# A change to a kernel

A Trainium2 kernel in raw Bass. Each change is traced through the code before it is run; then its result is given, and at the end why.

## The inputs

From the reference program:

~~~python
D_MODEL = 1024
BATCH = 1
SEQ = 256
DEPTH = 1
GRID_W = 64
EPS = 1e-6
GLA_HEADS = 4
GLA_DK = 64
GLA_DV = 128
GLA_RANK = 16
GLA_NORMALIZER = 16.0
GLA_CHUNK = 64
ATT_HEADS = 8
ATT_KV_HEADS = 2
ATT_DH = 64
Q_BLOCK = 128
ROPE_THETA = 10000.0
N_EXPERTS = 32
TOP_K = 4
D_FF = D_MODEL
SWIGLU_ALPHA = 1.702
SWIGLU_LIMIT = 7.0
EXPERT_BLOCK = 256
GLA_QK = GLA_HEADS * GLA_DK
GLA_V = GLA_HEADS * GLA_DV
ATT_Q = ATT_HEADS * ATT_DH
ATT_KV = ATT_KV_HEADS * ATT_DH
D_MIX = GLA_V + ATT_Q
IN_SPLITS = (GLA_QK, GLA_QK, GLA_V, GLA_V, GLA_RANK, GLA_RANK, ATT_Q, ATT_KV, ATT_KV)
D_IN = GLA_QK * 2 + GLA_V * 2 + GLA_RANK * 2 + ATT_Q + ATT_KV * 2
kernel_name = "hybrid_gla_axialgqa_moe_encoder"
_drawn_inputs = setup_inputs
def setup_inputs(seed: int = 0) -> dict:
    key = jax.random.key(seed)
    ks = jax.random.split(key, 20)
    f32 = jnp.float32
    L = DEPTH
    def nrm(k, shape, scale):
        return jax.random.normal(k, shape, f32) * scale
    def gain(k, shape):
        return 1.0 + 0.05 * jax.random.normal(k, shape, f32)
    return {
        "x": nrm(ks[0], (BATCH, SEQ, D_MODEL), 1.0),
        "mix_norm_g": gain(ks[1], (L, D_MODEL)),
        "w_in": nrm(ks[2], (L, D_MODEL, D_IN), D_MODEL ** -0.5),
        "w_gate_f": nrm(ks[3], (L, GLA_RANK, GLA_QK), GLA_RANK ** -0.5),
        "b_gate_f": nrm(ks[4], (L, GLA_QK), 0.1),
        "w_gate_b": nrm(ks[5], (L, GLA_RANK, GLA_QK), GLA_RANK ** -0.5),
        "b_gate_b": nrm(ks[6], (L, GLA_QK), 0.1),
        "gla_head_g": gain(ks[7], (L, GLA_DV)),
        "q_norm_g": gain(ks[8], (L, ATT_DH)),
        "k_norm_g": gain(ks[9], (L, ATT_DH)),
        "w_out": nrm(ks[10], (L, D_MIX, D_MODEL), D_MIX ** -0.5),
        "ffn_norm_g": gain(ks[11], (L, D_MODEL)),
        "w_router": nrm(ks[12], (L, D_MODEL, N_EXPERTS), D_MODEL ** -0.5),
        "b_router": nrm(ks[13], (L, N_EXPERTS), 0.01),
        "w1": nrm(ks[14], (L, N_EXPERTS, D_MODEL, 2 * D_FF), D_MODEL ** -0.5),
        "b1": nrm(ks[15], (L, N_EXPERTS, 2 * D_FF), 0.02),
        "w2": nrm(ks[16], (L, N_EXPERTS, D_FF, D_MODEL), D_FF ** -0.5),
        "b2": nrm(ks[17], (L, N_EXPERTS, D_MODEL), 0.02),
        "final_norm_g": gain(ks[18], (D_MODEL,)),
    }
def setup_inputs(seed=0):
    import zlib
    import numpy as np
    out = dict(_drawn_inputs(seed))
    spreads = {}
    factors = {'q_norm_g': 4.03, 'k_norm_g': 3.393, 'b1': 5.42, 'b2': 6.244}
    for name, (base, spread) in spreads.items():
        noise = np.random.default_rng([zlib.crc32(name.encode()), seed]).standard_normal(out[name].shape)
        drawn = base * np.exp(spread * noise) if base else spread * noise
        out[name] = __import__('jax').numpy.asarray(drawn.astype(out[name].dtype))
    for name, factor in factors.items():
        out[name] = (out[name] * factor).astype(out[name].dtype)
    return out
~~~

## The kernel

This version passes the check below. Parts that the changes do not touch are left out, as marked.

~~~python
from contextlib import ExitStack
import numpy as np
import concourse.bass as bass
from concourse import mybir
F32 = mybir.dt.float32
I32 = mybir.dt.int32
U32 = mybir.dt.uint32
BF16 = mybir.dt.bfloat16
ALU = mybir.AluOpType
ACT = mybir.ActivationFunctionType
AX = mybir.AxisListType
P = 128
SEQ = 256
TILES = SEQ // P
D = 1024
KD = D // P
EPS = 1e-6
GRID_W = 64
GLA_HEADS, DK, DV, RANK, CHUNK = 4, 64, 128, 16, 64
GLA_NORMALIZER = 16.0
CHUNKS = SEQ // CHUNK
HEADS, KV_HEADS, DH = 8, 2, 64
ROPE_THETA = 10000.0
EXPERTS, TOP_K, FF = 32, 4, 1024
ALPHA, LIMIT = 1.702, 7.0
GLA_QK, GLA_V, ATT_Q, ATT_KV = GLA_HEADS * DK, GLA_HEADS * DV, HEADS * DH, KV_HEADS * DH
C_GQ = 0
C_GK = C_GQ + GLA_QK
C_GV = C_GK + GLA_QK
C_GR = C_GV + GLA_V
C_ZG = C_GR + GLA_V
C_AQ = C_ZG + 2 * RANK
C_AK = C_AQ + ATT_Q
C_AV = C_AK + ATT_KV
D_IN = C_AV + ATT_KV
CAP = 64
GROUPS = P // CAP
ROUNDS = SEQ // CAP
FG = FF // GROUPS
SUB = FG // P
SLOTS = 16
SLOT = 2048
B1_ROWS = (32, 64)
FIN_G_ROW = 96
WORK = 14080
EARLY = 4
FIRST = SLOTS + EARLY
W1_CHUNKS = KD
W2_CHUNKS = SUB
PER_EXPERT = W1_CHUNKS + W2_CHUNKS
UNROLL = 4
PER_BODY = UNROLL * PER_EXPERT
assert PER_BODY % SLOTS == 0 and EXPERTS % UNROLL == 0 and GROUPS * 1024 == SLOT
LOADS_PER_BODY = PER_BODY // SLOTS
TABLE = ROUNDS * EXPERTS + UNROLL
ATT_PAIRS = HEADS // KV_HEADS
PARTS = 3
def shape_constants():
    p = np.arange(P)
    ident = np.eye(P)
    iota = np.tile(np.arange(CAP), (P, GROUPS))
    before = (p[:, None] < p[None, :]) * 1.0
    ones = np.ones((P, P))
    keep = np.tile((np.arange(2 * SEQ) % CHUNK != 0) * 1.0, (P, 1))
    half = DH // 4
    inv = ROPE_THETA ** (-np.arange(half, dtype=np.float32) / np.float32(half))
    token = np.arange(TILES)[None, :] * P + p[:, None]
    ang = np.stack([token // GRID_W, token % GRID_W], -1)[..., None].astype(np.float32) * inv.astype(np.float32)
    cos = np.cos(ang.astype(np.float32))
    sin = np.sin(ang.astype(np.float32))
    cos = np.stack([cos, cos], 3).reshape(P, TILES * DH)
    sin = np.stack([-sin, sin], 3).reshape(P, TILES * DH)
    return {
        "c_keep": [ident, iota, before, ones],
        "c_front": [keep, cos, sin],
    }
def encoder_layer(nc, x, w_in, w_out, w_router, w1, b1, w2, b2, gate_w, columns, rows, final_g,
                  c_keep, c_front, later, split, out):
    ctx = ExitStack()
    with ctx:
        def sb(name, shape, dt=F32):
            return ctx.enter_context(nc.sbuf_tensor(name, shape, dt))[tuple(slice(None) for _ in shape)]
        def sem(name):
            return ctx.enter_context(nc.semaphore(name))
        ring = sb("ring", [P, SLOTS * SLOT])
        h = sb("h", [P, TILES, D])
        tok = sb("tok", [P, TILES, D])
        ckeep = sb("ckeep", [P, 4 * P])
        ident, iota, before, ones = (ckeep[:, i * P:(i + 1) * P] for i in range(4))
        biases = sb("biases", [P, D])
        b2_sb = biases[0:EXPERTS, :]
        b1_sb = [biases[r:r + GROUPS, :] for r in B1_ROWS]
        split_sb = sb("split_sb", [P, P])
        wr_sb = sb("wr_sb", [P, KD, EXPERTS])
        col = sb("col", [P, 2 * KD + 4])
        mix_g, ffn_g, gate_b = col[:, 0:KD], col[:, KD:2 * KD], col[:, 2 * KD:2 * KD + 4]
        later_sb = sb("later_sb", [P, CHUNK], I32)
        stat = sb("stat", [P, 144])
        extra = sb("extra", [1, 4], I32)
        fin_g = biases[FIN_G_ROW:FIN_G_ROW + 1, :]
        work = sb("work", [P, WORK])
        class Carve:
            def __init__(self, base, start=0):
                self.base, self.at = base, start
            def __call__(self, *shape):
                n = int(np.prod(shape))
                piece = self.base[:, self.at:self.at + n]
                self.at += n
                if len(shape) == 2:
                    piece = piece.rearrange("p (a b) -> p a b", b=shape[1])
                elif len(shape) == 3:
                    piece = piece.rearrange("p (a b c) -> p a b c", b=shape[1], c=shape[2])
                return piece
        front = Carve(work)
        turned = front(KD, SEQ)
        gqk = front(2, 2 * SEQ)
        zg = front(SEQ)
        wg = front(4 * P)
        cfront = front(2 * SEQ + 2 * TILES * DH)
        keep = cfront[:, 0:2 * SEQ]
        cos = cfront[:, 2 * SEQ:2 * SEQ + TILES * DH].rearrange("p (t d) -> p t d", d=DH)
        sin = cfront[:, 2 * SEQ + TILES * DH:2 * SEQ + 2 * TILES * DH].rearrange("p (t d) -> p t d", d=DH)
        QK = ATT_Q + ATT_KV
        at_raw = front.at
        raw = front(TILES, QK)
        at_rot = front.at
        rot = front(TILES, QK)
        swp = front(TILES, QK)
        tab = front(2, 2, TILES * DH)
        qkT = front(5, SEQ)
        av = front(TILES, ATT_KV)
        gv = front(TILES, GLA_V)
        at_sg = front.at
        sg = front(TILES, GLA_V)
        att2 = front(2, 2 * SEQ)
        row = front(2 * DH + DV + EXPERTS)
        q_g, k_g, head_g, router_b = row[:, 0:DH], row[:, DH:2 * DH], row[:, 2 * DH:2 * DH + DV], row[:, 2 * DH + DV:]
        assert front.at <= WORK
        reuse = Carve(work, at_raw)
        att01 = reuse(2, 2 * SEQ)
        reuse = Carve(work, at_sg)
        diag = reuse(SEQ)
        rms = reuse(SEQ)
        reuse = Carve(work, at_rot)
        prob = reuse(2, 2 * SEQ)
        probT = reuse(2, 2 * SEQ)
        mix = [att01[:, 0, :], att01[:, 1, :], att2[:, 0, :], att2[:, 1, :]]
        scratch = Carve(ring, 10 * SLOT)
        gA, gM, gB, gX = (scratch(4, SEQ) for _ in range(4))
        decayed = Carve(ring, KD * D_IN)
        kk = decayed(4, 7, CHUNK)
        assert decayed.at <= 10 * SLOT
        w_in_sb = ring[:, 0:KD * D_IN].rearrange("p (k n) -> p k n", n=D_IN)
        w_out_att = ring[:, 12 * SLOT:14 * SLOT].rearrange("p (k n) -> p k n", n=D)
        w_out_gla = ring[:, 14 * SLOT:16 * SLOT].rearrange("p (k n) -> p k n", n=D)
        early = [work[:, KD * SEQ + i * SLOT:KD * SEQ + (i + 1) * SLOT] for i in range(EARLY)]
        back = Carve(work)
        logit = back(TILES, EXPERTS)
        top = back(TILES, 8)
        topi = back(TILES * 8)
        topf = back(TILES, 8)
        chosen = back(TILES, EXPERTS)
        weight = back(TILES, EXPERTS)
        rank = back(TILES, EXPERTS)
        rank_t = back(TILES, TABLE)
        gate_t = back(TILES, TABLE)
        onehot = back(TILES * CAP // 2).bitcast(BF16).rearrange("p (t c) -> p t c", c=CAP)
        gated = back(TILES, P)
        at_gatedT = back.at
        gatedT = back(TILES, P)
        xg = back(KD * CAP)
        assert back.at <= KD * SEQ
        reuse = Carve(work, at_gatedT)
        hit = reuse(TILES, TOP_K * EXPERTS)
        back = Carve(work, KD * SEQ + EARLY * SLOT)
        at_glu = back.at
        glu = back(FG)
        lin = back(FG)
        sig = back(FG)
        hidT = back(SUB, P)
        part0 = back(TILES * D // 2).bitcast(BF16).rearrange("p (t d) -> p t d", d=D)
        gateT = back(SEQ)
        res = back(D // GROUPS)
        reuse = Carve(work, at_glu)
        left = reuse(TILES, D)
        assert back.at <= WORK
        parts12 = tok.bitcast(BF16).rearrange("p t (i d) -> p t i d", i=PARTS - 1)
        parts = [[part0[:, t, :]] + [parts12[:, t, i, :] for i in range(PARTS - 1)] for t in range(TILES)]
        bank = [ctx.enter_context(nc.psum_tensor(f"bank{i}", [P, 512], F32))[:, :] for i in range(8)]
        names = """x0_in x1_in ident_in col_in const_in w_out_att_in w_out_gla_in fin_g_in fin_g_ps stored
            sq_done var_done rstd_done xT_ps xT_v xT_a diag_done rms_ps rms_sb pass1 pass2 pass3
            zg_sb gqk_sb raw_sb raw_sq hss_done hvar_done hrstd_done tab_done rope_done wr_done
            gates_ps gates_sb gabs gln arg_done exp_done gla_ready kk_done
            gv_sb gr_sig swish_ps sg_done qkT_ps qkT_sb
            score_ps nmax_done prob_done prob_normed probT_ps probT_a probT_v attT_ps attT_sb att_used
            backward_ps mix_ps mix_a mix_done ogla_ps ogla_sq ogla_var ogla_rstd ogla_sb
            glaT_ps glaT_v glaT_a h_ps h_done hsq var2 rstd2 hT_ps hT_v hT_a
            n2_done part0 left1 part1 part2
            logit_ps top_done wexp_done chosen_done rank_ps count_ps tables_done gateT_ps gateT_sb extra_done
            onehot_ready gathered xg_ready glu_ready sig_ready hid_ready combined
            gated_ready gatedT_ps gatedT_sb hidT_ps hidT_sb res_ready chunk_used
            y_done y_gained ysq ysum var3 rstd3 fin_a fin_v
            act_step dve_step pool_step""".split()
        S = type("Semaphores", (), {n: sem(n) for n in names})
        win_in = [sem(f"win_in{k}") for k in range(KD)]
        slot_in = [sem(f"slot_in{s}") for s in range(SLOTS)]
        early_in = [sem(f"early_in{s}") for s in range(EARLY)]
        b1_in = [sem(f"b1_in{i}") for i in range(2)]
        Y = (0, 1, 3, 4)
        block = ctx.enter_context(nc.Block())
        def slot_of(c):
            return (c - EARLY) % SLOTS
        def slot(s):
            return ring[:, s * SLOT:(s + 1) * SLOT]
        def by_half(chunk):
            return chunk.rearrange("p (j n) -> p j n", n=D)
        @block.sync
        def _(sp):
            sp.dma_start(h[:, 0, :], x[0:P, :]).then_inc(S.x0_in, 16)
            sp.dma_start(ckeep, c_keep).then_inc(S.ident_in, 16)
            sp.dma_start(h[:, 1, :], x[P:SEQ, :]).then_inc(S.x1_in, 16)
            sp.dma_start(col, columns).then_inc(S.col_in, 16)
            for k in range(KD):
                sp.dma_start(w_in_sb[:, k, :], w_in[k * P:(k + 1) * P, :]).then_inc(win_in[k], 16)
                if k == 2:
                    sp.dma_start(cfront, c_front).then_inc(S.const_in, 16)
                    sp.dma_start(row, rows).then_inc(S.const_in, 16)
                    sp.dma_start(wg[0:2 * RANK, :], gate_w).then_inc(S.const_in, 16)
            sp.dma_start(later_sb, later).then_inc(S.const_in, 16)
            sp.dma_start(wr_sb, w_router.rearrange("p (k e) -> p k e", e=EXPERTS)).then_inc(S.const_in, 16)
            for r in B1_ROWS:
                sp.dma_start(split_sb[r:r + GROUPS, :], split).then_inc(S.const_in, 16)
            sp.dma_start(b2_sb, b2).then_inc(S.const_in, 16)
            sp.dma_start(fin_g, final_g).then_inc(S.fin_g_in, 16)
            def load_b1(n, e):
                sp.dma_start(b1_sb[n % 2].rearrange("j (g f) -> j g f", g=2),
                             b1[e].rearrange("(g j f) -> j g f", g=2, j=GROUPS)).then_inc(b1_in[n % 2], 16)
            load_b1(0, 0)
            load_b1(1, 1)
            for kv in range(KV_HEADS):
                sp.dma_start(w_out_att[kv * DH:(kv + 1) * DH, :, :],
                             w_out[GLA_V + kv * 4 * DH:GLA_V + (kv + 1) * 4 * DH, :].rearrange("(b p) n -> p b n", p=DH))\
                    .then_inc(S.w_out_att_in, 16)
            sp.dma_start(w_out_gla, w_out[0:GLA_V, :].rearrange("(k p) n -> p k n", p=P)).then_inc(S.w_out_gla_in, 16)
            def load(to, loaded, e, r):
                if r < W1_CHUNKS:
                    sp.dma_start(to, w1[e, r * P:(r + 1) * P, :]).then_inc(loaded, 16)
                else:
                    s = r - W1_CHUNKS
                    sp.dma_start(by_half(to), w2[e].rearrange("(j s p) n -> s p j n", j=GROUPS, p=P)[s]).then_inc(loaded, 16)
            def first_ring(s):
                load(slot(s), slot_in[s], s // PER_EXPERT, s % PER_EXPERT)
            def load_early(i):
                load(early[i], early_in[i], (SLOTS + i) // PER_EXPERT, (SLOTS + i) % PER_EXPERT)
            for s in range(9):
                sp.wait_ge(S.pass3, min(KD, ((s + 1) * SLOT - 1) // D_IN + 1))
                first_ring(s)
            sp.wait_ge(S.kk_done, 1)
            load_early(0)
            sp.wait_ge(S.mix_ps, 2)
            for s in range(9, 12):
                first_ring(s)
            sp.wait_ge(S.attT_ps, ATT_PAIRS)
            for i in range(1, EARLY):
                load_early(i)
            sp.wait_ge(S.att_used, 1)
            for s in range(12, 14):
                first_ring(s)
            sp.wait_ge(S.h_ps, TILES)
            for s in range(14, SLOTS):
                first_ring(s)
            sp.wait_ge(S.extra_done, 1)
            rounds = sp.value_load(extra[0:1, 0:1], min_val=0, max_val=ROUNDS - 1)
            def refill(it, used, e):
                c = SLOTS + used
                q, r = divmod(c, PER_EXPERT)
                if r == 0:
                    sp.wait_ge(S.chunk_used, it * PER_BODY + ((q - 2) * PER_EXPERT + W1_CHUNKS))
                    load_b1(q, e)
                sp.wait_ge(S.chunk_used, it * PER_BODY + (used + 1))
                load(slot(slot_of(c)), slot_in[slot_of(c)], e, r)
            for c in range(FIRST, FIRST + SLOTS):
                q, r = divmod(c, PER_EXPERT)
                sp.wait_ge(S.chunk_used, c - FIRST + 1)
                if r == 0:
                    sp.wait_ge(S.chunk_used, (q - 2) * PER_EXPERT + W1_CHUNKS)
                    load_b1(q, q)
                load(slot(slot_of(c)), slot_in[slot_of(c)], q, r)
            bodies = EXPERTS // UNROLL
            with sp.Fori(0, rounds * bodies + (bodies - 1)) as it:
                for used in range(FIRST, FIRST + PER_BODY):
                    refill(it, used, (it * UNROLL + (SLOTS + used) // PER_EXPERT) % EXPERTS)
            last = rounds * bodies + (bodies - 1)
            for used in range(FIRST, PER_BODY - SLOTS):
                refill(last, used, EXPERTS - UNROLL + (SLOTS + used) // PER_EXPERT)
            for t in range(TILES):
                for nb in range(2):
                    cols = slice(nb * 512, (nb + 1) * 512)
                    sp.wait_ge((S.fin_a, S.fin_v)[nb], t + 1)
                    sp.dma_start(out[t * P:(t + 1) * P, cols], tok[:, t, cols]).then_inc(S.stored, 16)
            sp.wait_ge(S.stored, 16 * 2 * TILES)
        @block.gpsimd
        def _(pool):
            minus_half = stat[:, 64:96]
            pool.memset(minus_half, -0.5).then_inc(S.pool_step, 1)
            pool.wait_ge(S.pool_step, 1)
            def rsqrt(to, of, n):
                return pool.tensor_tensor(to, of, minus_half[:, 0:n], ALU.pow)
            for t in range(TILES):
                pool.wait_ge(S.var_done, t + 1)
                rsqrt(stat[:, 4 + t:5 + t], stat[:, 2 + t:3 + t], 1).then_inc(S.rstd_done, 1)
            pool.wait_ge(S.const_in, 16 * 8)
            pool.wait_ge(S.col_in, 16)
            pool.tensor_tensor(wr_sb, wr_sb, ffn_g.rearrange("p (k o) -> p k o", o=1).broadcast_to([P, KD, EXPERTS]), ALU.mult)\
                .then_inc(S.wr_done, 1)
            pool.wait_ge(S.hvar_done, 1)
            rsqrt(stat[:, 28:48], stat[:, 8:28], 20).then_inc(S.hrstd_done, 1)
            pool.wait_ge(S.swish_ps, TILES)
            sg8 = sg.rearrange("p t (h d) -> p (t h) d", d=DV)
            pool.tensor_tensor(sg8, sg8, head_g.rearrange("p (o d) -> p o d", o=1).broadcast_to([P, TILES * GLA_HEADS, DV]),
                               ALU.mult).then_inc(S.sg_done, 1)
            pool.wait_ge(S.ogla_var, 1)
            rsqrt(stat[:, 56:64], stat[:, 48:56], 8).then_inc(S.ogla_rstd, 1)
            for t in range(TILES):
                pool.wait_ge(S.var2, t + 1)
                rsqrt(stat[:, 4 + t:5 + t], stat[:, 2 + t:3 + t], 1).then_inc(S.rstd2, 1)
                if t == 0:
                    pool.wait_ge(S.n2_done, 1)
                    pool.wait_ge(S.part0, 1)
                    pool.tensor_tensor(left[:, 0, :], tok[:, 0, :], parts[0][0], ALU.subtract).then_inc(S.left1, 1)
            for t in range(TILES):
                pool.wait_ge(S.part1, t + 1)
                pool.tensor_tensor(parts[t][2], left[:, t, :], parts[t][1], ALU.subtract).then_inc(S.part2, 1)
            for t in range(TILES):
                pool.wait_ge(S.var3, t + 1)
                rsqrt(stat[:, 4 + t:5 + t], stat[:, 2 + t:3 + t], 1).then_inc(S.rstd3, 1)
        @block.scalar
        def _(act):
            act.wait_ge(S.x0_in, 16)
            nc.scalar.activation(rot.rearrange("p a b -> p (a b)")[:, 0:D], h[:, 0, :], ACT.Square,
                                 accum_out=stat[:, 0:1]).then_inc(S.sq_done, 1)
            act.wait_ge(S.col_in, 16)
            for k in (2, 3, 6, 7):
                act.wait_ge(S.xT_ps, k // 2 + 1)
                nc.scalar.activation(turned[:, k, :], bank[7][:, (k % 2) * SEQ:(k % 2 + 1) * SEQ], ACT.Copy,
                                     scale=mix_g[:, k:k + 1]).then_inc(S.xT_a, 1)
            act.wait_ge(S.rms_ps, 1)
            nc.scalar.activation(rms, bank[6][:, 0:SEQ], ACT.Copy).then_inc(S.rms_sb, 1)
            act.wait_ge(S.rstd_done, TILES)
            act.wait_ge(S.pass1, 1)
            for t in range(TILES):
                inv = stat[:, 4 + t:5 + t]
                nc.scalar.activation(raw[:, t, 0:ATT_Q].rearrange("p (b k d) -> p k b d", k=KV_HEADS, d=DH),
                                     bank[3 + t][:, :].rearrange("p (k b d) -> p k b d", k=KV_HEADS, d=DH), ACT.Copy,
                                     scale=inv).then_inc(S.raw_sb, 1)
            for t in range(TILES):
                inv = stat[:, 4 + t:5 + t]
                nc.scalar.activation(raw[:, t, ATT_Q:QK], bank[5][:, t * SEQ:t * SEQ + ATT_KV], ACT.Copy,
                                     scale=inv).then_inc(S.raw_sb, 1)
                nc.scalar.activation(av[:, t, :], bank[5][:, t * SEQ + ATT_KV:(t + 1) * SEQ], ACT.Copy,
                                     scale=inv).then_inc(S.raw_sb, 1)
            act.wait_ge(S.gates_sb, 1)
            nc.scalar.activation(gA, gM, ACT.Abs).then_inc(S.gabs, 1)
            act.wait_ge(S.gabs, 1)
            nc.scalar.activation(gA, gA, ACT.Exp, scale=-1.0).then_inc(S.gabs, 1)
            act.wait_ge(S.gabs, 2)
            nc.scalar.activation(gA, gA, ACT.Ln, bias=1.0).then_inc(S.gln, 1)
            act.wait_ge(S.raw_sb, 3 * TILES)
            nc.scalar.activation(rot, raw, ACT.Square).then_inc(S.raw_sq, 1)
            act.wait_ge(S.arg_done, 1)
            nc.scalar.activation(gX, gA, ACT.Exp, scale=1.0 / GLA_NORMALIZER).then_inc(S.exp_done, 1)
            act.wait_ge(S.exp_done, 1)
            nc.scalar.activation(gA, gA, ACT.Exp, scale=-1.0 / GLA_NORMALIZER).then_inc(S.exp_done, 1)
            act.wait_ge(S.arg_done, 2)
            nc.scalar.activation(gB, gB, ACT.Exp, scale=1.0 / GLA_NORMALIZER).then_inc(S.exp_done, 1)
            nc.scalar.activation(gM, gM, ACT.Exp, scale=1.0 / GLA_NORMALIZER).then_inc(S.exp_done, 1)
            act.wait_ge(S.pass2, KD)
# ... lines 378 to 382 left out
            def weights_out(i):
                act.wait_ge(S.probT_ps, i + 1)
                if i >= 1:
                    act.wait_ge(S.attT_ps, i)
                nc.scalar.activation(probT[:, 0, :], bank[6][:, :], ACT.Copy).then_inc(S.probT_a, 1)
            def gla_scores(pair):
                act.wait_ge(S.mix_ps, pair + 1)
                nc.scalar.activation(mix[2 * pair], bank[3][:, :], ACT.Copy).then_inc(S.mix_a, 1)
# ... lines 391 to 435 left out
            def expert(n):
                act.wait_ge(S.glu_ready, n + 1)
                nc.scalar.activation(sig, glu, ACT.Sigmoid, scale=ALPHA).then_inc(S.sig_ready, 1)
                act.wait_ge(S.hidT_ps, n + 1)
                nc.scalar.activation(hidT, bank[5][:, :].rearrange("p (s q) -> p s q", q=P), ACT.Copy)\
                    .then_inc(S.hidT_sb, 1)
                act.wait_ge(S.gatedT_ps, n + 1)
                nc.scalar.activation(gatedT, bank[7][:, 0:SEQ].rearrange("p (t q) -> p t q", q=P), ACT.Copy)\
                    .then_inc(S.gatedT_sb, 1)
                act.wait_ge(S.chunk_used, (n + 1) * PER_EXPERT)
                nc.scalar.activation(res, bank[2][:, :], ACT.Copy).then_inc(S.res_ready, 1)
            for n in range(UNROLL):
                expert(n)
            bodies = EXPERTS // UNROLL
            act.wait_ge(S.extra_done, 1)
            rounds = act.value_load(extra[0:1, 0:1], min_val=0, max_val=ROUNDS - 1)
            with act.Fori(1, rounds * bodies + bodies) as it:
                for q in range(UNROLL):
                    expert(it * UNROLL + q)
            for t in range(TILES):
                for nb in range(2):
# ... lines 457 to 464 left out
        def _(dve):
            steps = [0]
            def step(ins):
                steps[0] += 1
                ins.then_inc(S.dve_step, 1)
                dve.wait_ge(S.dve_step, steps[0])
            def mean_eps(out_, in_, n):
                return nc.vector.tensor_scalar(out_, in_, 1.0 / n, EPS, ALU.mult, ALU.add)
            dve.wait_ge(S.x1_in, 16)
            step(nc.vector.scalar_tensor_tensor(swp.rearrange("p a b -> p (a b)")[:, 0:D], h[:, 1, :], 1.0, h[:, 1, :],
# ... lines 475 to 514 left out
            NH = HEADS + KV_HEADS
# ... lines 516 to 522 left out
            def chunked(buf, direction):
                return buf[:, 2 * direction:2 * direction + 2, :].rearrange("p g (c i) -> p (g c) i", i=CHUNK)
            mid = (CHUNK // 2 - 1, CHUNK // 2)
            edge = (CHUNK - 1, 0)
# ... lines 527 to 558 left out
            def pairs(buf, d):
                return buf[:, 2 * d:2 * d + 2, :].rearrange("p g t -> p (g t)")
            dve.wait_ge(S.exp_done, 4)
            for d in range(2):
# ... lines 563 to 578 left out
            def carry(d, to, of, c):
                return nc.vector.tensor_tensor(kk[:, 2 * d:2 * d + 2, to, :], kk[:, 2 * d:2 * d + 2, of, :],
                                               dec4[:, d, :, c:c + 1].broadcast_to([P, 2, CHUNK]), ALU.mult)
            carry(0, 1, 0, 1)
# ... lines 583 to 592 left out
            def row_maxima(i):
                dve.wait_ge(S.score_ps, i + 1)
                nm = stat[:, 96 + 4 * i:100 + 4 * i]
                for kv in range(KV_HEADS):
                    last = nc.vector.tensor_reduce(nm[:, 2 * kv:2 * kv + 2],
                                                   bank[(5, 2)[kv]][:, :].rearrange("p (t s) -> p t s", s=SEQ), AX.X, ALU.max)
                step(last)
                nc.vector.tensor_scalar(nm, nm, -1.0, None, ALU.mult).then_inc(S.nmax_done, 1)
            def normalise(i):
                dve.wait_ge(S.prob_done, 4 * i + 4)
                sums = stat[:, 112 + 4 * i:116 + 4 * i]
                step(nc.vector.reciprocal(sums, sums))
                for kv in range(KV_HEADS):
                    for t in range(TILES):
                        w = prob[:, kv, t * SEQ:(t + 1) * SEQ]
                        last = nc.vector.tensor_scalar(w, w, sums[:, 2 * kv + t:2 * kv + t + 1], None, ALU.mult)
                last.then_inc(S.prob_normed, 1)
            def weights_out(i):
                dve.wait_ge(S.probT_ps, i + 1)
                if i >= 1:
                    dve.wait_ge(S.attT_ps, i)
                nc.vector.tensor_copy(probT[:, 1, :], bank[7][:, :]).then_inc(S.probT_v, 1)
# ... lines 615 to 731 left out
            def gather_mask(n):
                for t in range(TILES):
                    last = nc.vector.tensor_scalar(onehot[:, t, :], iota[:, 0:CAP], rank_t[:, t, bass.ds(n, 1)], None,
                                                   ALU.is_equal)
                last.then_inc(S.onehot_ready, 1)
            def gathered_out(n):
                dve.wait_ge(S.gathered, n + 1)
                nc.vector.tensor_tensor(xg.rearrange("p (k c) -> p k c", c=CAP), bank[6][:, :].rearrange("p (k c) -> p k c", c=CAP),
                                        ffn_g.rearrange("p (k o) -> p k o", o=1).broadcast_to([P, KD, CAP]), ALU.mult)\
                    .then_inc(S.xg_ready, 1)
            def expert(n):
                dve.wait_ge(S.gatedT_ps, n)
                for t in range(TILES):
                    last = nc.vector.tensor_scalar(gated[:, t, :], iota, rank_t[:, t, bass.ds(n, 1)],
                                                   gate_t[:, t, bass.ds(n, 1)], ALU.is_equal, ALU.mult)
                last.then_inc(S.gated_ready, 1)
                dve.wait_ge(S.gathered, n + 1)
                gather_mask(n + 1)
                dve.wait_ge(S.chunk_used, n * PER_EXPERT + W1_CHUNKS)
                nc.vector.tensor_scalar(glu, bank[2][:, :], LIMIT, None, ALU.min).then_inc(S.glu_ready, 1)
                nc.vector.tensor_scalar(lin, bank[5][:, :], LIMIT, -LIMIT, ALU.min, ALU.max).then_inc(S.dve_step, 1)
                dve.wait_ge(S.dve_step, n * 2 + (base + 1))
                nc.vector.scalar_tensor_tensor(lin, lin, 1.0, glu, ALU.add, ALU.mult).then_inc(S.dve_step, 1)
                dve.wait_ge(S.dve_step, n * 2 + (base + 2))
                dve.wait_ge(S.sig_ready, n + 1)
                nc.vector.tensor_tensor(lin, lin, sig, ALU.mult).then_inc(S.hid_ready, 1)
                gathered_out(n + 1)
# ... lines 759 to 763 left out
            base = steps[0]
            for n in range(UNROLL):
                expert(n)
            bodies = EXPERTS // UNROLL
            dve.wait_ge(S.extra_done, 1)
            rounds = dve.value_load(extra[0:1, 0:1], min_val=0, max_val=ROUNDS - 1)
            with dve.Fori(1, rounds * bodies + bodies) as it:
                for q in range(UNROLL):
                    expert(it * UNROLL + q)
            for t in range(TILES):
                dve.wait_ge(S.combined, rounds * (TILES * EXPERTS) + (TILES * (EXPERTS - 1) + t + 1))
                for nb in range(2):
                    nc.vector.tensor_tensor(h[:, t, nb * 512:(nb + 1) * 512], bank[Y[2 * t + nb]][:, :],
# ... lines 777 to 796 left out
        def _(pe):
# ... lines 798 to 809 left out
            def xT(k, t=None):
                return turned[:, k, :] if t is None else turned[:, k, t * P:(t + 1) * P]
            for k in range(KD):
                pe.wait_ge(win_in[k], 16)
                pe.wait_ge((S.xT_v, S.xT_a)[k // 2 % 2], 2 * (k // 4) + k % 2 + 1)
                a, z = k == 0, k == KD - 1
                def put(o, l, r, first):
                    return mm(o, l, r, start=a and first, stop=z, skip_group_check=True)
                w = w_in_sb[:, k, :]
                put(bank[2][0:2 * RANK, 0:SEQ], w[:, C_ZG:C_AQ], xT(k), True)
# ... lines 820 to 832 left out
            def gates():
                pe.wait_ge(S.zg_sb, 1)
                pe.wait_ge(S.gqk_sb, 2)
                pe.wait_ge(S.const_in, 16 * 8)
                for g in range(4):
                    last = mm(bank[g // 2][:, (g % 2) * SEQ:(g % 2 + 1) * SEQ], wg[0:2 * RANK, g * P:(g + 1) * P],
                              zg[0:2 * RANK, :], start=True, stop=True)
                last.then_inc(S.gates_ps, 1)
# ... lines 841 to 847 left out
            def turn_qk():
                pe.wait_ge(S.rope_done, 1)
                pe.wait_ge(S.gv_sb, TILES)
                for b in range(5):
                    for t in range(TILES):
                        o = (b % 2) * SEQ + t * P
                        last = nc.tensor.transpose(bank[(5, 2, 6)[b // 2]][:, o:o + P], rot[:, t, b * P:(b + 1) * P], ident)
                    if b in (1, 3, 4):
                        last.then_inc(S.qkT_ps, 1)
# ... lines 857 to 863 left out
            def scores(i):
                if i == 0:
                    pe.wait_ge(S.qkT_sb, 3)
                else:
                    pe.wait_ge(S.prob_done, 4 * i)
                for t in range(TILES):
                    for kv in range(KV_HEADS):
                        rows_ = slice(kv * DH, (kv + 1) * DH)
                        last = mm(bank[(5, 2)[kv]][:, t * SEQ:(t + 1) * SEQ], qkT[rows_, i, t * P:(t + 1) * P],
                                  qkT[rows_, 4, :], start=True, stop=True)
                last.then_inc(S.score_ps, 1)
            def turn_weights(i):
                pe.wait_ge(S.prob_normed, i + 1)
                if i >= 1:
                    pe.wait_ge(S.probT_a, i)
                    pe.wait_ge(S.probT_v, i)
                for kv in range(KV_HEADS):
                    for st in range(TILES):
                        for t in range(TILES):
                            o = st * SEQ + t * P
                            s = t * SEQ + st * P
                            last = nc.tensor.transpose(bank[6 + kv][:, o:o + P], prob[:, kv, s:s + P], ident)
                last.then_inc(S.probT_ps, 1)
            def values(i):
                pe.wait_ge(S.probT_a, i + 1)
                pe.wait_ge(S.probT_v, i + 1)
                if i == 2:
                    pe.wait_ge(S.mix_done, 2)
                for st in range(TILES):
                    for kv in range(KV_HEADS):
                        last = mm(bank[i // 2][kv * DH:(kv + 1) * DH, (i % 2) * SEQ:(i % 2 + 1) * SEQ],
                                  av[:, st, kv * DH:(kv + 1) * DH], probT[:, kv, st * SEQ:(st + 1) * SEQ],
                                  start=st == 0, stop=st == TILES - 1, skip_group_check=True)
                last.then_inc(S.attT_ps, 1)
            OFF_DIAGONAL = ((0, 0, 64, 1, 0, 0), (0, 0, 128, 2, 0, 1), (0, 0, 128, 3, 0, 5), (1, 0, 64, 3, 0, 4),
                            (1, 64, 64, 2, 1, 4), (1, 0, 128, 1, 1, 2), (1, 0, 128, 0, 1, 5), (0, 64, 64, 0, 1, 0))
            def head_rows(odd):
                return slice(odd * DK, (odd + 1) * DK)
            def chunk_of(buf, odd, d, pair, c):
                return buf[head_rows(odd), 2 * d + pair, c * CHUNK:(c + 1) * CHUNK]
            def place(odd, st, lo, n, i):
                return bank[3 + odd][lo:lo + n, st * SEQ + i * CHUNK:st * SEQ + (i + 1) * CHUNK]
            def diagonal(pair, back):
                fwd = 1 - back
                for c in range(CHUNKS):
                    lo = (c % 2) * CHUNK
                    g = (2 * back + c // 2) * CHUNK
                    backward = mm(bank[1][lo:lo + CHUNK, g:g + CHUNK], chunk_of(gA, back, 1, pair, c), chunk_of(gX, back, 1, pair, c),
                                  start=True, stop=True)
                    if back == 0 and c == CHUNKS - 1:
                        backward.then_inc(S.backward_ps, 1)
                    last = mm(place(fwd, c // 2, lo, CHUNK, c), chunk_of(gA, fwd, 0, pair, c), chunk_of(gX, fwd, 0, pair, c),
                              start=True, stop=True)
                return last
            def gla_first(pair):
                if pair == 0:
                    pe.wait_ge(S.gla_ready, 6)
                    pe.wait_ge(S.kk_done, 1)
                    pe.wait_ge(S.swish_ps, TILES)
                else:
                    pe.wait_ge(S.mix_done, pair)
                diagonal(pair, 0)
            def gla_second(pair):
                for st, lo, n, i, d, at in OFF_DIAGONAL:
                    for odd in range(2):
                        keys = kk[head_rows(odd), 2 * d + pair, at:at + n // CHUNK, :].rearrange("p s i -> p (s i)")
                        mm(place(odd, st, lo, n, i), keys, chunk_of(gB, odd, d, pair, i), start=True, stop=True)
                pe.wait_ge(S.backward_ps, pair + 1)
                diagonal(pair, 1).then_inc(S.mix_ps, 1)
            def gla_outputs(hd):
                for t in range(TILES):
                    for st in range(TILES):
                        last = mm(bank[3 + t][:, hd * DV:(hd + 1) * DV], mix[hd][:, st * SEQ + t * P:st * SEQ + (t + 1) * P],
                                  gv[:, st, hd * DV:(hd + 1) * DV], start=st == 0, stop=st == TILES - 1)
                return last
            scores(0)
            gla_first(0)
# ... lines 941 to 958 left out
            def turn_heads(k0, done):
                for t, b in enumerate((5, 2)):
                    for k in range(4):
                        last = nc.tensor.transpose(bank[b][:, k * P:(k + 1) * P], tok[:, t, (k0 + k) * P:(k0 + k + 1) * P], ident)
                    last.then_inc(done, 1)
            pe.wait_ge(S.w_out_att_in, 32)
            pe.wait_ge(S.attT_sb, 2)
            for t in range(TILES):
                if t == 1:
                    pe.wait_ge(S.ogla_sb, TILES)
                for k in range(4):
                    for nb in range(2):
                        last = mm(bank[Y[2 * t + nb]][:, :], xT(4 + k, t), w_out_att[:, k, nb * 512:(nb + 1) * 512],
                                  start=k == 0, stop=False, skip_group_check=True)
            last.then_inc(S.att_used, 1)
            pe.wait_ge(S.ogla_sb, TILES)
            turn_heads(0, S.glaT_ps)
            pe.wait_ge(S.w_out_gla_in, 16)
            for t in range(TILES):
                pe.wait_ge((S.glaT_v, S.glaT_a)[t], 1)
                for k in range(4):
                    for nb in range(2):
                        last = mm(bank[Y[2 * t + nb]][:, :], xT(k, t), w_out_gla[:, k, nb * 512:(nb + 1) * 512],
                                  start=False, stop=k == 3, skip_group_check=True)
                last.then_inc(S.h_ps, 1)
            pe.wait_ge(S.wr_done, 1)
            for t in range(TILES):
                for half, b in enumerate(((5, 2), (6, 7))[t]):
                    pe.wait_ge(S.h_done, 2 * t + half + 1)
                    for k in range(4):
                        kb = half * 4 + k
                        last = nc.tensor.transpose(bank[b][:, k * P:(k + 1) * P], h[:, t, kb * P:(kb + 1) * P], ident)
                    last.then_inc(S.hT_ps, 1)
            for t in range(TILES):
                for k in range(KD):
                    if k % 4 == 0:
                        pe.wait_ge((S.hT_v, S.hT_a)[k // 4], t + 1)
                    last = mm(bank[3][:, t * EXPERTS:(t + 1) * EXPERTS], xT(k, t), wr_sb[:, k, :], start=k == 0, stop=k == KD - 1)
            last.then_inc(S.logit_ps, 1)
            def split_of(n):
                return split_sb[B1_ROWS[n]:B1_ROWS[n] + GROUPS, :]
            def start_hidden(n, q, it):
                pe.wait_ge(b1_in[q % 2], (it * (UNROLL // 2) + (q // 2 + 1)) * 16)
                for g in (1, 0):
                    if g == 0 and n is not None:
                        pe.wait_ge(S.res_ready, n)
                    mm(bank[(2, 5)[g]][:, :], split_of(q % 2), b1_sb[q % 2][:, g * FG:(g + 1) * FG], start=True, stop=False,
                       skip_group_check=True)
            start_hidden(None, 0, 0)
            pe.wait_ge(S.chosen_done, 1)
            mm(bank[0][:, 0:EXPERTS], before, chosen[:, 0, :], start=True, stop=True)
            mm(bank[0][:, EXPERTS:2 * EXPERTS], ones, chosen[:, 0, :], start=True, stop=False)
            mm(bank[0][:, EXPERTS:2 * EXPERTS], before, chosen[:, 1, :], start=False, stop=True).then_inc(S.rank_ps, 1)
            mm(bank[1][:, 0:EXPERTS], ones, chosen[:, 0, :], start=True, stop=False)
            mm(bank[1][:, 0:EXPERTS], ones, chosen[:, 1, :], start=False, stop=True).then_inc(S.count_ps, 1)
            def turn_gates():
                pe.wait_ge(S.tables_done, 1)
                for t in range(TILES):
                    last = nc.tensor.transpose(bank[7][0:EXPERTS, t * P:(t + 1) * P], gate_t[:, t, 0:EXPERTS], ident)
                last.then_inc(S.gateT_ps, 1)
            def start_row(i):
                t, nb = divmod(i, 2)
                if i == 0:
                    pe.wait_ge(S.gateT_sb, 1)
                    pe.wait_ge(S.extra_done, 1)
                mm(bank[Y[i]][:, :], gateT[0:EXPERTS, t * P:(t + 1) * P], b2_sb[:, nb * 512:(nb + 1) * 512],
                   start=True, stop=False, skip_group_check=True)
            def gather(n):
                pe.wait_ge(S.onehot_ready, n + 1)
                pe.wait_ge(S.xg_ready, n)
                for k in range(KD):
                    for i in range(PARTS):
                        for t in range(TILES):
                            last = mm(bank[6][:, k * CAP:(k + 1) * CAP], parts[t][i][:, k * P:(k + 1) * P], onehot[:, t, :],
                                      start=i == 0 and t == 0, stop=i == PARTS - 1 and t == TILES - 1)
                last.then_inc(S.gathered, 1)
            def combine(i, stop=False):
                t, j = divmod(i, 2)
                last = mm(bank[Y[i]][:, :], gatedT[j * CAP:(j + 1) * CAP, t, :], res[j * CAP:(j + 1) * CAP, :],
                          start=False, stop=stop, skip_group_check=True)
                if j == 1:
                    last.then_inc(S.combined, 1)
            def loaded(q, r, it):
                c = q * PER_EXPERT + r
                first = isinstance(it, int)
                if first and c < SLOTS:
                    pe.wait_ge(slot_in[c], 16)
                    return slot(c)
                if first and c < FIRST:
                    pe.wait_ge(early_in[c - SLOTS], 16)
                    return early[c - SLOTS]
                pe.wait_ge(slot_in[slot_of(c)], (it * LOADS_PER_BODY + ((c - EARLY) // SLOTS + 1)) * 16)
                return slot(slot_of(c))
            def expert(n, q, it, first=False, second=False):
                if not first:
                    start_hidden(n, q, it)
                pe.wait_ge(S.xg_ready, n + 1)
                for k in range(W1_CHUNKS):
                    chunk = loaded(q, k, it)
                    for j in range(GROUPS):
                        for g in range(2):
                            last = mm(bank[(2, 5)[g]][j * CAP:(j + 1) * CAP, :], xg[:, k * CAP:(k + 1) * CAP],
                                      chunk[:, g * FF + j * FG:g * FF + (j + 1) * FG], start=False, stop=k == KD - 1,
                                      skip_group_check=True)
                    last.then_inc(S.chunk_used, 1)
                    if second and k % 2 == 0:
                        start_row(k // 2)
                    if not first and k % 2 == 1:
                        combine(k // 2)
                gather(n + 1)
                pe.wait_ge(S.hid_ready, n + 1)
                for s in range(SUB):
                    last = nc.tensor.transpose(bank[5][:, s * P:(s + 1) * P], lin[:, s * P:(s + 1) * P], ident)
                last.then_inc(S.hidT_ps, 1)
                pe.wait_ge(S.gated_ready, n + 1)
                if first:
                    pe.wait_ge(S.gateT_sb, 1)
                else:
                    pe.wait_ge(S.gatedT_sb, n)
                for t in range(TILES):
                    last = nc.tensor.transpose(bank[7][:, t * P:(t + 1) * P], gated[:, t, :], ident)
                last.then_inc(S.gatedT_ps, 1)
                pe.wait_ge(S.hidT_sb, n + 1)
                for s in range(W2_CHUNKS):
                    chunk = by_half(loaded(q, W1_CHUNKS + s, it))
                    for half in range(GROUPS):
                        for j in range(GROUPS):
                            last = mm(bank[2][j * CAP:(j + 1) * CAP, :], hidT[:, s, half * CAP:(half + 1) * CAP],
                                      chunk[:, half, j * 512:(j + 1) * 512], start=s == 0 and half == 0,
                                      stop=s == SUB - 1 and half == GROUPS - 1, skip_group_check=True)
                    last.then_inc(S.chunk_used, 1)
            for t in range(TILES):
                pe.wait_ge(S.part2, t + 1)
            gather(0)
            turn_gates()
            for q in range(UNROLL):
                expert(q, q, 0, first=q == 0, second=q == 1)
            bodies = EXPERTS // UNROLL
            pe.wait_ge(S.extra_done, 1)
            rounds = pe.value_load(extra[0:1, 0:1], min_val=0, max_val=ROUNDS - 1)
            with pe.Fori(1, rounds * bodies + bodies) as it:
                for q in range(UNROLL):
                    expert(it * UNROLL + q, q, it)
            pe.wait_ge(S.res_ready, rounds * EXPERTS + EXPERTS)
            for i in range(4):
                combine(i, stop=True)
            pe.wait_ge(S.fin_g_in, 16)
            pe.wait_ge(S.xg_ready, rounds * EXPERTS + (EXPERTS + 1))
            for nb in range(2):
                last = mm(bank[5 + nb][:, :], ones[FIN_G_ROW:FIN_G_ROW + 1, :], fin_g[:, nb * 512:(nb + 1) * 512],
                          start=True, stop=True)
            last.then_inc(S.fin_g_ps, 1)
def kernel(x, mix_norm_g, w_in, w_gate_f, b_gate_f, w_gate_b, b_gate_b, gla_head_g, q_norm_g, k_norm_g,
           w_out, ffn_norm_g, w_router, b_router, w1, b1, w2, b2, final_norm_g):
    import concourse.bacc as bacc
    from concourse.bass_utils import run_bass_kernel_spmd
    def by_partition(v):
        return np.asarray(v).reshape(-1, P).T
    gate_w = np.zeros((2 * RANK, 2 * GLA_QK), np.float32)
    gate_w[0:RANK, 0:GLA_QK] = np.asarray(w_gate_f)[0]
    gate_w[RANK:, GLA_QK:] = np.asarray(w_gate_b)[0]
    columns = np.concatenate([by_partition(v) for v in (mix_norm_g, ffn_norm_g, b_gate_f, b_gate_b)], 1)
    rows = np.concatenate([np.asarray(v).reshape(-1) for v in (q_norm_g, k_norm_g, gla_head_g, b_router)])
    consts = {k: np.concatenate(v, 1).astype(np.float32) for k, v in shape_constants().items()}
    i = np.arange(P)
    arrays = {
        "x": np.asarray(x)[0],
        "w_in": np.asarray(w_in)[0],
        "w_out": np.asarray(w_out)[0],
        "w_router": np.asarray(w_router)[0].reshape(KD, P, EXPERTS).transpose(1, 0, 2).reshape(P, KD * EXPERTS),
        "w1": np.asarray(w1)[0],
        "b1": np.asarray(b1)[0],
        "w2": np.asarray(w2)[0],
# ... lines 1132 to 1143 left out
    for name, a in arrays.items():
        a = np.ascontiguousarray(a)
        feeds[f"in_{name}_dram"] = a
        aps[name] = nc.dram_tensor(f"in_{name}_dram", a.shape, mybir.dt.from_np(a.dtype), kind="ExternalInput").ap()
    aps["out"] = nc.dram_tensor("out_dram", (SEQ, D), F32, kind="ExternalOutput").ap()
    encoder_layer(nc, **aps)
    r = run_bass_kernel_spmd(nc, [feeds], core_ids=[0])
    return r.results[0]["out_dram"].reshape(1, SEQ, D)
~~~

## The check

Each version is built for the chip and then run in the instruction-level simulator with its race detector on. The run must end, and the outputs must be finite and agree with the reference within bounds. A version can fail by a data race, a semaphore race, a deadlock, NaN or inf, wrong values, a read of memory that it has not written, or a refusal by the build. The simulator fills memory that was never written with NaN and refuses most reads of bytes that still belong to an earlier tile.

## Change 1, to the kernel above

~~~diff
--- before.py
+++ after.py
@@ -44,7 +44,8 @@
 FIN_G_ROW = 96
 WORK = 14080
 EARLY = 4
-FIRST = SLOTS + EARLY
+EARLY_AT = 36
+PEELED = EARLY_AT + EARLY + SLOTS
 W1_CHUNKS = KD
 W2_CHUNKS = SUB
 PER_EXPERT = W1_CHUNKS + W2_CHUNKS
@@ -210,6 +211,8 @@
         block = ctx.enter_context(nc.Block())
         def slot_of(c):
             return (c - EARLY) % SLOTS
+        def first_slot_of(c):
+            return c % SLOTS
         def slot(s):
             return ring[:, s * SLOT:(s + 1) * SLOT]
         def by_half(chunk):
@@ -251,7 +254,7 @@
             def first_ring(s):
                 load(slot(s), slot_in[s], s // PER_EXPERT, s % PER_EXPERT)
             def load_early(i):
-                load(early[i], early_in[i], (SLOTS + i) // PER_EXPERT, (SLOTS + i) % PER_EXPERT)
+                load(early[i], early_in[i], (EARLY_AT + i) // PER_EXPERT, (EARLY_AT + i) % PER_EXPERT)
             for s in range(9):
                 sp.wait_ge(S.pass3, min(KD, ((s + 1) * SLOT - 1) // D_IN + 1))
                 first_ring(s)
@@ -279,20 +282,26 @@
                     load_b1(q, e)
                 sp.wait_ge(S.chunk_used, it * PER_BODY + (used + 1))
                 load(slot(slot_of(c)), slot_in[slot_of(c)], e, r)
-            for c in range(FIRST, FIRST + SLOTS):
+            def refill_first(c, s, behind):
                 q, r = divmod(c, PER_EXPERT)
-                sp.wait_ge(S.chunk_used, c - FIRST + 1)
+                sp.wait_ge(S.chunk_used, c - behind + 1)
                 if r == 0:
                     sp.wait_ge(S.chunk_used, (q - 2) * PER_EXPERT + W1_CHUNKS)
                     load_b1(q, q)
-                load(slot(slot_of(c)), slot_in[slot_of(c)], q, r)
+                load(slot(s), slot_in[s], q, r)
+            for c in range(SLOTS, EARLY_AT):
+                refill_first(c, first_slot_of(c), SLOTS)
+            for c in range(EARLY_AT + EARLY, PEELED):
+                refill_first(c, slot_of(c), SLOTS + EARLY)
+            start = PEELED - SLOTS
             bodies = EXPERTS // UNROLL
-            with sp.Fori(0, rounds * bodies + (bodies - 1)) as it:
-                for used in range(FIRST, FIRST + PER_BODY):
+            whole = (EXPERTS * PER_EXPERT - PEELED) // PER_BODY
+            with sp.Fori(0, rounds * bodies + whole) as it:
+                for used in range(start, start + PER_BODY):
                     refill(it, used, (it * UNROLL + (SLOTS + used) // PER_EXPERT) % EXPERTS)
-            last = rounds * bodies + (bodies - 1)
-            for used in range(FIRST, PER_BODY - SLOTS):
-                refill(last, used, EXPERTS - UNROLL + (SLOTS + used) // PER_EXPERT)
+            last = rounds * bodies + whole
+            for used in range(start, (bodies - whole) * PER_BODY - SLOTS):
+                refill(last, used, whole * UNROLL + (SLOTS + used) // PER_EXPERT)
             for t in range(TILES):
                 for nb in range(2):
                     cols = slice(nb * 512, (nb + 1) * 512)
@@ -1041,12 +1050,12 @@
             def loaded(q, r, it):
                 c = q * PER_EXPERT + r
                 first = isinstance(it, int)
-                if first and c < SLOTS:
-                    pe.wait_ge(slot_in[c], 16)
-                    return slot(c)
-                if first and c < FIRST:
-                    pe.wait_ge(early_in[c - SLOTS], 16)
-                    return early[c - SLOTS]
+                if first and c < EARLY_AT:
+                    pe.wait_ge(slot_in[first_slot_of(c)], (c // SLOTS + 1) * 16)
+                    return slot(first_slot_of(c))
+                if first and c < EARLY_AT + EARLY:
+                    pe.wait_ge(early_in[c - EARLY_AT], 16)
+                    return early[c - EARLY_AT]
                 pe.wait_ge(slot_in[slot_of(c)], (it * LOADS_PER_BODY + ((c - EARLY) // SLOTS + 1)) * 16)
                 return slot(slot_of(c))
             def expert(n, q, it, first=False, second=False):
~~~

### Trace

1. The hunks, in order.
 - Constants: `FIRST` (20) goes; `EARLY_AT = 36` and `PEELED = EARLY_AT + EARLY + SLOTS` = 56 arrive.
 - `first_slot_of(c)` is added as `c % SLOTS`, beside the old `slot_of(c)` = `(c - EARLY) % SLOTS`.
 - `load_early(i)` now fetches chunk 36+i rather than 16+i into `early[i]`, on `early_in[i]`.
 - The SP refill part: `refill_first` over chunks 16..35 and then 40..55, a new `start`, a new `whole`, and new bounds for the Fori and its tail. It touches `slot_in`, `chunk_used`, `b1_in`, the ring and `b1_sb`.
 - `loaded` on the PE gets new branches for c < 36 and c < 40. No PSUM bank, shape or allocation changes.

2. Constants by value: FG = 1024/2 = 512, SUB = 512/128 = 4, PER_EXPERT = 8 + 4 = 12, PER_BODY = 48, LOADS_PER_BODY = 3. Expert 0 owns chunks 0..11, expert 1 owns 12..23, expert 2 owns 24..35 and expert 3 owns 36..47. The early chunks 36..39 are therefore the first four W1 chunks of expert 3.

3. Is every slot written only after its former chunk was read? Chunk 16 goes to slot 0 behind `chunk_used` >= 16-16+1 = 1, so chunk 0 is used. Chunk 31 goes to slot 15 behind 16. Chunk 32 goes to slot 0 behind 17, so chunk 16 is used. Chunk 35 goes to slot 3 behind 20. In the second loop, chunk 40 goes to slot (40-4)%16 = 4, whose former chunk is 20; the wait is 40-20+1 = 21. Chunk 51 goes to slot 15 behind 32, after chunk 31. Chunk 52 goes to slot 0 behind 33, after chunk 32. Chunk 55 goes to slot 3 behind 36. Each wait is the index of the former occupant plus one, and `last.then_inc(S.chunk_used, 1)` sits on the last matmul of a chunk. The Trainium skill's TensorE page states that matmuls start and end in program order, so this count covers all of the chunk's reads. The ring reuse closes.

4. Do the `slot_in` counts match? Slot 0 receives chunks 0, 16, 32, 52 as loads 1 to 4; `(c // SLOTS + 1) * 16` gives 16, 32, 48 for the first three, and the old formula gives 48//16+1 = 4 for chunk 52. Slot 4 receives 4, 20, 40: loads 1, 2, 3, with (40-4)//16+1 = 3. In the PE loop at it=1, c=0 (chunk 48, slot 12): 3 + (-1+1) = 3, and slot 12 received 12, 28, 48. The counts agree. A second load of a slot is issued only after the PE passed the first one's full count, so no two loads on one semaphore are in flight together, which is the hazard the Trainium skill names for DMA semaphores.

5. Do the loop bounds cover all chunks? `whole` = (384-56)//48 = 6. With rounds = 0, the Fori covers chunks 56..343 in 6 trips of 48, from used = 40..87. The tail runs used = 40..79, offsets 56..95, so chunks 344..383, with e up to 24 + 95//12 = 31. That is 384 exactly. Each further round adds 8 trips of 48. Reuse in the loop: used 40, c = 56, slot 4, wait 41, and its former chunk is 40. The weight chunks are complete.

6. The early buffers: are they still intact when expert 3 reads them? They occupy `work` columns 2048 to 10239, and the `back` carve lies below 2048 or from 10240 up. The printed back half does not write there, so the longer life is harmless. The four loads keep their waits (`kk_done`, `attT_ps`).

7. Side effects keyed to chunk numbers: the bias load rides on `if r == 0:` ... `load_b1(q, q)`. Which c with r == 0 are visited? `load_b1(0, 0)` and `load_b1(1, 1)` come at the start. `range(SLOTS, EARLY_AT)` is 16..35, where r == 0 only at 24, giving q = 2. `range(EARLY_AT + EARLY, PEELED)` is 40..55, where r == 0 only at 48, giving q = 4. Chunk 36 is q = 3, r = 0, and it lies in neither range: it is loaded by `load_early(0)`, whose body is a single `load(...)` with no `load_b1`. Does the Fori make up for it? There c starts at 56; the zeros are 60, 72, 84, 96, so q = 5, 6, 7, 8. The bias load of expert 3 in the first pass is issued nowhere. In the former code the early chunks were 16..19 with no multiple of 12 among them, and chunk 36 was the first one of the Fori.

8. Consequence on the PE: `start_hidden(3, 3, 0)` waits `b1_in[1]` >= (0 + 3//2 + 1) * 16 = 32. The increments to `b1_in[1]` so far are the single 16 from `load_b1(1, 1)`. The next one is `load_b1(5, ...)` at c = 60. The call is the first statement of `expert(3, ...)`, ahead of any of its matmuls, so `chunk_used` stands at 36 at most.

9. Can the SP reach c = 60 with `chunk_used` at 36? Chunk 48 waits 29 and then (4-2)*12+8 = 32: passes. Chunk 55 waits 36: passes. The Fori at it = 0, used = 40 waits `it * PER_BODY + (used + 1)` = 41, which needs chunks 36..40 used by expert 3. The SP stops there. Even past that, c = 60 with q = 5 waits 3*12+8 = 44, and only then issues the load. The SP waits for the PE's count above 36 and the PE waits for the SP's bias load: a cycle, on every schedule, whatever value `rounds` has.

10. Could something fail before expert 3? Chunk 24 loads b1 of expert 2 after `chunk_used` >= 9 and then >= 8, with row group 0 already consumed by expert 0's `start_hidden`. Expert 2 waits `b1_in[0]` >= 32, which is met. The b1 of expert 4 is loaded after 32, past expert 2's bias read. Chunks 16..35 each need only progress of 16 chunks earlier, so experts 0 to 2 run through. No race appears on this path in the printed lines.

11. Weighing: the slot, count and bound arithmetic of the change is sound, but moving the early chunks onto the start of expert 3 drops its `load_b1`. The semaphore `b1_in[1]` stays at 16 while 32 is awaited, and the one later increment lies behind that wait. The stale bias row is never read, because the wait holds, so wrong values are not met first. The forecast is a hang at expert 3, with the PE and the SP stuck on each other.

Verdict before the run: it deadlocks (chance of passing: 2 in 100).

### Result

The version deadlocked.

~~~text
DeadlockException: Deadlock detected!
simulate(): machine quiescent with 22 timeline(s) still parked — deadlock:
  core 0 I-1426: parked on SemWait { wait: SyncWait { sync_type: semaphore, id: 204, ant_name: Some("chunk_used"), wait_mode: sem_ge_imm, wait_value: Some(44), wait_reg: None }, receive_overhead_ns: 7 }
  core 0 I-2591: parked on SemWait { wait: SyncWait { sync_type: semaphore, id: 245, ant_name: Some("b1_in1"), wait_mode: sem_ge_imm, wait_value: Some(32), wait_reg: None }, receive_overhead_ns: 29 }
  core 0 I-3327: parked on SemWait { wait: SyncWait { sync_type: semaphore, id: 204, ant_name: Some("chunk_used"), wait_mode: sem_ge_reg, wait_value: None, wait_reg: Some("SP_tmp_205") }, receive_overhead_ns: 0 }
  core 0 I-851: parked on SemWait { wait: SyncWait { sync_type: semaphore, id: 209, ant_name: Some("var3"), wait_mode: sem_ge_imm, wait_value: Some(1), wait_reg: None }, receive_overhead_ns: 35 }
[cut]
~~~

## Trying a fix

Steps 7 to 9 found this: I-2591, parked on `b1_in1` for 32, is `start_hidden(3, 3, 0)`; I-3327 on `SP_tmp_205` fits SP's first `refill`. The 44 fits DVE's `expert(3)`. SP must issue `load_b1(3, 3)` after `chunk_used` 20, before the Fori.

~~~diff
--- before.py
+++ after.py
@@ -292,4 +292,7 @@
             for c in range(SLOTS, EARLY_AT):
                 refill_first(c, first_slot_of(c), SLOTS)
+            q = EARLY_AT // PER_EXPERT
+            sp.wait_ge(S.chunk_used, (q - 2) * PER_EXPERT + W1_CHUNKS)
+            load_b1(q, q)
             for c in range(EARLY_AT + EARLY, PEELED):
                 refill_first(c, slot_of(c), SLOTS + EARLY)
~~~

The bias of expert 3 now arrives as the second load on `b1_in[1]`, so 32 is reached. Count 20 lies after expert 1 has read that row group, and chunk 35 already waited for it, so no new cycle arises. Expert 5's load waits for 44 and gives 48, as the PE expects. What remains is a fault that the hang hid, in the longer-lived early buffers or in left-out lines; the printed counts and bounds make that unlikely. Chance of passing: 94 in 100.

The patched version passed the check.

The run confirms that the hang is gone, and the check found no second fault behind it; it was not run on a chip. The patch cures the fault and keeps `EARLY_AT = 36`. Its wait for 20 adds no order, since chunk 35 has just waited for it. "must issue `load_b1(3, 3)` after `chunk_used` 20" is too strict: 13 already covers expert 1's bias read. Setting `EARLY_AT` to 37 is another possible place.

## Why change 1 failed

The rule comes from the code: every awaited count needs enough increments whose issue does not depend on that wait being passed. Before the change, the early chunks were 16..19, none divisible by 12, and chunk 36 was the Fori's first refill, so `if r == 0:` saw it. The cycle is in the program's own waits, so a chip would hang too (not run).

The trace in hindsight. The forecast was right. Step 7 decided it by listing which chunks with r == 0 each loop visits, and steps 8 and 9 closed the cycle.

One detail is false. Step 11 says "the one later increment lies behind that wait". There are several: each Fori trip holds two odd-numbered bias loads, at c = 60 and c = 84 in the first. All lie behind the wait for 41, so the cycle stands.

The slot, load-count and bound sums of steps 2 to 5 recount correctly, and the patched version passed with them unchanged. The failing run bears out step 10 in that experts 0 to 2 got through. Step 6 rests partly on left-out lines; the pass of the patched version agrees with it. The trace named no second fault, and none showed.

To carry over. When a change moves chunks from one loading path to another, list every side effect keyed to the chunk number, such as a bias load at `r == 0`, and check that each awaited increment still has an issuer that can reach it without that wait being passed first.
